# A change to a kernel

A Trainium2 kernel in Tile for eight cores. Each change is traced through the code before it is run; then its result is given, and at the end why.

## The inputs

From the reference program:

~~~python
D_MODEL = 1024
BATCH = 1
SEQ = 256
DEPTH = 2
CTX_LEN = 256
GRID_W = 64
N_MIXERS = 2
N_HEADS = 8
HEAD_DIM = 64
V_DIM = 2 * HEAD_DIM
QK_WIDTH = N_HEADS * 2 * HEAD_DIM
V_WIDTH = N_HEADS * V_DIM
ROPE_THETA = 10000.0
ROPE_PAIRS = HEAD_DIM // 4
N_FOURIER_GROUPS = 4
FOURIER_GROUP = D_MODEL // N_FOURIER_GROUPS
D_FF = 2816
N_MOD = 9
Q_BLOCK = 128
EPS = 1e-6
N_ATTN_LAYERS = (DEPTH + N_MIXERS - 1) // N_MIXERS
N_FOURIER_LAYERS = DEPTH // N_MIXERS
kernel_name = "hybrid_diffattn_fnet_macaron_dit_block"
_drawn_inputs = setup_float32
def setup_float32(seed: int = 0) -> dict:
    key = jax.random.key(0)
    ks = jax.random.split(key, 24)
    nrm = jax.random.normal
    f32 = jnp.float32
    NA, NF = N_ATTN_LAYERS, N_FOURIER_LAYERS
    return {
        "x": nrm(ks[0], (BATCH, SEQ, D_MODEL), f32),
        "c": nrm(ks[1], (BATCH, D_MODEL), f32),
        "ctx": nrm(ks[2], (BATCH, CTX_LEN, D_MODEL), f32),
        "c_ctx": nrm(ks[3], (D_MODEL,), f32),
        "norm_g": 1.0 + 0.05 * nrm(ks[4], (DEPTH, 3, D_MODEL), f32),
        "w_mod": 0.5 * nrm(ks[5], (DEPTH, D_MODEL, N_MOD * D_MODEL), f32) * D_MODEL ** -0.5,
        "b_mod": 0.01 * nrm(ks[6], (DEPTH, N_MOD * D_MODEL), f32),
        "ffn1_w_gu": nrm(ks[7], (DEPTH, D_MODEL, 2 * D_FF), f32) * D_MODEL ** -0.5,
        "ffn1_w_d": nrm(ks[8], (DEPTH, D_FF, D_MODEL), f32) * D_FF ** -0.5,
        "ffn2_w_gu": nrm(ks[9], (DEPTH, D_MODEL, 2 * D_FF), f32) * D_MODEL ** -0.5,
        "ffn2_w_d": nrm(ks[10], (DEPTH, D_FF, D_MODEL), f32) * D_FF ** -0.5,
        "attn_w_qkv": nrm(ks[11], (NA, D_MODEL, 2 * QK_WIDTH + V_WIDTH), f32) * D_MODEL ** -0.5,
        "attn_w_o": nrm(ks[12], (NA, V_WIDTH, D_MODEL), f32) * V_WIDTH ** -0.5,
        "attn_q_g": 1.0 + 0.05 * nrm(ks[13], (NA, HEAD_DIM), f32),
        "attn_k_g": 1.0 + 0.05 * nrm(ks[14], (NA, HEAD_DIM), f32),
        "attn_lam_q1": 0.1 * nrm(ks[15], (NA, HEAD_DIM), f32),
        "attn_lam_k1": 0.1 * nrm(ks[16], (NA, HEAD_DIM), f32),
        "attn_lam_q2": 0.1 * nrm(ks[17], (NA, HEAD_DIM), f32),
        "attn_lam_k2": 0.1 * nrm(ks[18], (NA, HEAD_DIM), f32),
        "attn_sub_g": 1.0 + 0.05 * nrm(ks[19], (NA, V_DIM), f32),
        "fourier_w": nrm(ks[20], (NF, D_MODEL, D_MODEL), f32) * D_MODEL ** -0.5,
    }
def setup_float32(seed=0):
    import zlib
    import numpy as np
    out = dict(_drawn_inputs(seed))
    spreads = {}
    factors = {'norm_g': 2.694,
     'b_mod': 3.318,
     'attn_q_g': 8.0,
     'attn_k_g': 8.0,
     'attn_lam_q1': 6.559,
     'attn_lam_k1': 8.0,
     'attn_lam_q2': 6.974,
     'attn_lam_k2': 8.0,
     'attn_sub_g': 4.837}
    for name, (base, spread) in spreads.items():
        noise = np.random.default_rng([zlib.crc32(name.encode()), seed]).standard_normal(out[name].shape)
        drawn = base * np.exp(spread * noise) if base else spread * noise
        out[name] = __import__('jax').numpy.asarray(drawn.astype(out[name].dtype))
    for name, factor in factors.items():
        out[name] = (out[name] * factor).astype(out[name].dtype)
    return out
def setup_inputs():
    return {k: jnp.asarray(v).astype(jnp.bfloat16) for k, v in setup_float32(0).items()}
~~~

## The kernel

This version passes the check below. Parts that the changes do not touch are left out, as marked.

~~~python
import math
import numpy as np
import ml_dtypes
import concourse.bass as bass
from concourse import mybir
A8 = ("core_a", "core_b", "hbm")
ALU = mybir.AluOpType
AF = mybir.ActivationFunctionType
AX = mybir.AxisListType
F32, F16, BF, I32 = mybir.dt.float32, mybir.dt.float16, mybir.dt.bfloat16, mybir.dt.int32
GRP = [list(range(8))]
FF = 352
MT = ((0, 128), (128, 128), (256, 96))
def input_shard_spec():
    return {
        "c": (None, A8),
        "c_ctx": (A8,),
        "w_mod": (None, A8, None),
        "ffn1_w_d": (None, A8, None),
        "ffn2_w_d": (None, A8, None),
        "attn_w_o": (None, A8, None),
        "fourier_w": (None, None, A8),
    }
def _consts():
    n = np.arange(256)
    ang = 2 * np.pi * np.outer(n, n) / 256
    C = (np.cos(ang) / 16).reshape(2, 128, 256).transpose(1, 0, 2).reshape(128, 512)
    S = (np.sin(ang) / 16).reshape(2, 128, 256).transpose(1, 0, 2).reshape(128, 512)
    ident = np.eye(128)
    perm = np.zeros((128, 128))
    for p in range(128):
        perm[p ^ 16, p] = 1.0
    k16 = np.concatenate([ident, perm, C, S, -S], axis=1).astype(np.float16)
    blk = np.kron(np.eye(2), np.ones((64, 64))) / 64
    kbf = np.concatenate([ident, blk, np.full((128, 128), 1 / 1024), np.full((128, 128), 1 / 128)], axis=1)
    kbf = kbf.astype(ml_dtypes.bfloat16)
    rows = np.repeat(np.arange(4, dtype=np.float32), 64)
    cols = np.tile(np.arange(64, dtype=np.float32), 4)
    inv = (10000.0 ** (-(np.arange(16, dtype=np.float32) / 16))).astype(np.float32)
    a = np.concatenate([rows[:, None] * inv, cols[:, None] * inv], axis=-1).reshape(256, 2, 16)
    cos, sin = np.cos(a), np.sin(a)
    ct = np.zeros((128, 256), np.float32)
    st = np.zeros((128, 256), np.float32)
    for p in range(128):
        ax, hh, i = (p // 32) % 2, (p // 16) % 2, p % 16
        ct[p] = cos[:, ax, i]
        st[p] = sin[:, ax, i] * (-1.0 if hh == 0 else 1.0)
    kf = np.concatenate([ct, st], axis=1).astype(np.float32)
    return k16, kbf, kf
def kernel(tc, ins, outs):
    nc = tc.nc
    V, S, P, T, Y = nc.vector, nc.scalar, nc.gpsimd, nc.tensor, nc.sync
    ET = mybir.EngineType
    NOSYNC = mybir.DependencyInfo(mybir.DependencyClass.NoSync, mybir.DependencyReason.DATA)
    SYNC = mybir.DependencyInfo(mybir.DependencyClass.Sync, mybir.DependencyReason.DATA)
    c16, cbf, cf = _consts()
    d16, dbf, dfl = nc.inline_tensor(c16, name="k16"), nc.inline_tensor(cbf, name="kbf"), nc.inline_tensor(cf, name="kfl")
    pid = Y.partition_id()
    with tc.sbuf_pool(name="sb", bufs=1) as sb, tc.sbuf_pool(name="wk", bufs=2) as wk, tc.psum_pool(name="ps", bufs=1) as ps, tc.manual_schedule(engines={ET.PE, ET.Activation, ET.DVE, ET.SP, ET.Pool}):
        def bank(tag, bufs, dt=F32):
            return ps.tile([128, 512] if dt == F32 else [128, 1024], dt, tag=tag, bufs=bufs, name=tag)
        def gu_bank(dt=F32):
            return bank("gu", 3, dt)
        def dn_bank(dt=F32):
            return bank("dn", 3, dt)
        def sm_bank(dt=F32):
            return bank("sm", 2, dt)
        MW = {"m0": 32, "m1": 64, "m2": 24, "m3": 72}
        groups = [g.split() for g in "m0 m1 | p0 p1 h0 p0 p1 h1 h0 | h1 m2 p0 p1 | h0 h1 m3 p0 | h0 p1 h1 p0 | h0 s0 p1 h1 s1 | f h0 h1 | q0 q1 o0 o1".split("|")]
        loads = []
        last = {}
        paced = [0]
        def ld(out, in_, after=None):
            i = Y.dma_start(out=out, in_=in_)
            if paced[0]:
                tc.add_manual_dep(i.ins, loads[-paced[0]].ins.name, SYNC, reason="pace")
            if after is not None:
                tc.add_manual_dep(i.ins, after.ins.name, SYNC, reason="pace")
            loads.append(i)
            return i
        craw = sb.tile([128, 2], BF, name="craw")
        doh = nc.inline_tensor(np.repeat(np.eye(8, dtype=np.float32), 128, axis=0), name="doh")
        dsel = nc.inline_tensor(np.tile(np.eye(16), (8, 1)).astype(np.float16), name="dsel")
        wm0 = sb.tile([128, 9216], BF, tag="wm", name="wm0")
        k16 = sb.tile([128, 1792], F16, name="k16s")
        kbf = sb.tile([128, 512], BF, name="kbfs")
        kfl = sb.tile([128, 512], F32, name="kfls")
        id16, perm16 = k16[:, 0:128], k16[:, 128:256]
        idbf, blk64, on1024, on128 = kbf[:, 0:128], kbf[:, 128:256], kbf[:, 256:384], kbf[:, 384:512]
        xt = [wk.tile([128, 1024], BF, tag="rv", bufs=4, name=f"xt{g}") for g in range(4)]
        xo = sb.tile([64, 1024], BF, name="xo")
        bm = sb.tile([72, 2, 128], BF, name="bm")
        ng = sb.tile([48, 128], BF, name="ng")
        tok = [ins["ctx"][0][0:128, :], ins["ctx"][0][128:256, :], ins["x"][0][0:128, :], ins["x"][0][128:256, :]]
        wgu, wd = {}, {}
        def ld_gu(l, f, parts=1):
            w = sb.tile([128, 8, 2, FF], BF, name=f"wgu{l}{f}")
            wgu[l, f] = w
            n = 8 // parts
            out = []
            for j in range(2):
                src = ins[f"ffn{f}_w_gu"][l][:, bass.ds(pid * FF + j * 2816, FF)].rearrange("(k p) f -> p k f", p=128)
                for q in range(parts):
                    out.append(lambda o=w[:, q * n:(q + 1) * n, j, :], s=src[:, q * n:(q + 1) * n, :], **kw: ld(o, s, **kw))
            return out
        def ld_d(l, f, **kw):
            w = sb.tile([128, 3, 1024], BF, name=f"wd{l}{f}")
            ld(w[:, 0:2, :], ins[f"ffn{f}_w_d"][l][0:256, :].rearrange("(k p) f -> p k f", p=128), **kw)
            ld(w[0:96, 2, :], ins[f"ffn{f}_w_d"][l][256:352, :])
            wd[l, f] = w
        S.dma_start(out=craw[:, 0:1], in_=ins["c"][0].rearrange("(p o) -> p o", o=1))
        S.preload_act_table(AF.Silu)
        Y.dma_start(out=craw[:, 1:2], in_=ins["c_ctx"].rearrange("(p o) -> p o", o=1))
        ld(wm0[:, 0:2048], ins["w_mod"][0][:, 0:2048])
        ld(xt[0][:], tok[0])
        ld(k16[:, 0:256], d16[:, 0:256])
        S.dma_start(out=ng[:], in_=ins["norm_g"].rearrange("l j (a p) -> (l j a) p", p=128))
        S.dma_start(out=bm[:], in_=ins["b_mod"].rearrange("l (b p) -> b l p", p=128))
        S.dma_start(out=kbf[:], in_=dbf[:, :])
        ld(xt[1][:], tok[1])
        gu01 = ld_gu(0, 1, 2)
        eps = sb.tile([128, 1], F32, name="eps")
        V.memset(eps[:], 1e-6)
        mhalf = sb.tile([128, 1], F32, name="mhalf")
        V.memset(mhalf[:], -0.5)
        epsr = sb.tile([1, 128], F32, name="epsr")
        V.memset(epsr[:], 1e-6)
        ones1 = sb.tile([1, 128], F32, name="ones1")
        V.memset(ones1[:], 1.0)
        wz = sb.tile([128, 128], F16, name="wz")
        V.memset(wz[:], 0.0)
        def warm(n, tile=None):
            tile = sm_bank() if tile is None else tile
            for _ in range(n):
                T.matmul(tile[:, 0:128], lhsT=wz[:], rhs=wz[:], start=True, stop=True)
        def rsqrt(out, v, w, name):
            t = wk.tile([128, w], F32, tag=f"rs_t{w}", name=name + "t")
            u = wk.tile([128, w], F32, tag=f"rs_u{w}", name=name + "u")
            V.tensor_scalar(out.bitcast(I32), v.bitcast(I32), -0.5, float(0x5F1FFFF9), ALU.mult, ALU.add)
            yield
            V.tensor_tensor(t[:], out, out, ALU.mult)
            yield
            V.scalar_tensor_tensor(u[:], t[:], -0.703952253, v, ALU.mult, ALU.mult)
            yield
            V.scalar_tensor_tensor(out, u[:], 0.703952253 * 2.38924456, out, ALU.add, ALU.mult)
            yield
            V.tensor_tensor(t[:], out, out, ALU.mult)
            yield
            V.scalar_tensor_tensor(u[:], t[:], -0.5, v, ALU.mult, ALU.mult)
            yield
            V.scalar_tensor_tensor(out, u[:], 1.5, out, ALU.add, ALU.mult)
        RC = 0.4464307894023197
        def rsqrt2(out, v, w):
            t = wk.tile([128, w], F32, tag=f"rs_t{w}", name="rt_")[0:out.shape[0], :]
            V.tensor_scalar(out.bitcast(I32), v.bitcast(I32), -0.5, 1596981248.0, ALU.mult, ALU.add)
            yield
            V.tensor_tensor(t, out, out, ALU.mult)
            yield
            V.tensor_tensor(t, t, v, ALU.mult)
            yield
            V.scalar_tensor_tensor(t, t, -3.1110840511271336, t, ALU.add, ALU.mult)
            yield
            V.scalar_tensor_tensor(out, t, 4.351175813981286, out, ALU.add, ALU.mult)
            yield
        def run(*gens):
            gens = list(gens)
            while gens:
                for g in list(gens):
                    if next(g, StopIteration) is StopIteration:
                        gens.remove(g)
        def late(g, n):
            for _ in range(n):
                yield
            yield from g
        opened = []
        def out_tile(kind):
            c = kind[0]
            if c == "p":
                return wk.tile([128, 8, 128], F16, tag="rv", bufs=4, name="rv")
            if c == "h":
                return wk.tile([128, 8, 8, 16], F16, tag="hall", bufs=4, name="hall")
            if c == "m":
                return sb.tile([128, 8, MW[kind]], F32, name="mr" + kind)
            if c == "s":
                return wk.tile([128, 1], F32, tag="rft", name="rft")
            if c == "q":
                return wk.tile([128, 1024], F16, tag="rv", bufs=4, name="rq")
            if c == "f":
                return sb.tile([128, 8, 2, 16], F16, name="fr")
            return wk.tile([128, 1024], BF, tag="xr", name="oall")
        def view(kind, t):
            if kind[0] == "h":
                return t[:].rearrange("p r a t -> p r (a t)")
            if kind[0] == "f":
                return t[:].rearrange("p a h t -> p a (h t)")
            return t[:]
        def open_next():
            if not groups or opened:
                return
            kinds = groups.pop(0)
            ts = [out_tile(k) for k in kinds]
            vs = [view(k, t) for k, t in zip(kinds, ts)]
            cm = tc.collective(replica_groups=GRP, shared_outs=vs, sems=len(kinds), stream="g" + str(len(groups) % 4))
            cc = cm.__enter__()
            opened.append((list(zip(kinds, ts, vs, cc.sems)), cm, cc))
        def exchange(kind, in_):
            open_next()
            members, cm, cc = opened[0]
            k2, t, o, sem = members.pop(0)
            assert k2 == kind, (k2, kind)
            c = kind[0]
            pat = dict(rearrange="R p S f -> S p R f") if c in "pf" else dict(rearrange="R (S t) f -> S (R t) f") if c == "q" else dict(repeat="R p f -> S (R p) f" if c in "os" else "R p f -> S p R f")
            inc = cc.remote_dma_broadcast_einops(o, in_, remote_sem=sem, **pat)
            cc.wait_inc(sem, inc, acquire=[o])
            if not members:
                opened.pop()
                cm.__exit__(None, None, None)
                open_next()
            return t
        wms = [wm0]
        cs = sb.tile([128, 2], F16, name="cs")
        S.activation(cs[:], craw[:], AF.Silu)
        cop = {}
        cz = sb.tile([128, 32], F16, name="cz")
        P.memset(cz[:], 0.0)
        S.copy(cz[:, 0:1], cs[:, 0:1])
        def mods_partial(l, b0, b1, nv, name, stream, mk=None):
            n = b1 - b0
            pm = (mk or sm_bank)()
            for b in range(b0, b1):
                T.matmul(pm[:, (b - b0) * nv:(b - b0 + 1) * nv], lhsT=wms[l][:, b * 128:(b + 1) * 128], rhs=cs[:, 0:nv], start=True, stop=True)
            mine = sb.tile([128, n * nv], F32, name=name + "p")
            cop[name] = V.tensor_copy(mine[:], pm[:, 0:n * nv])
            return exchange(stream, mine[:])
        def mods_tail(l, n, n1):
            pm = gu_bank()
            mine = sb.tile([128, n], F32, name="m1p")
            for b in range(n):
                T.matmul(pm[:, b:b + 32], lhsT=wms[l][:, b * 128:(b + 1) * 128], rhs=cz[:], start=True, stop=True)
                if b == n1:
                    yield
            yield
            V.tensor_copy(mine[:], pm[:, 0:n])
            yield exchange("m3", mine[:])
        bt = sb.tile([128, 2, 72], F32, name="bt")
        gt = sb.tile([128, 2, 3, 8], F32, name="gt")
        md = {(0, 0): sb.tile([128, 9, 8], F32, name="md00"), (0, 1): sb.tile([128, 9, 8], F32, name="md01"), (1, 0): sb.tile([128, 9, 8], F32, name="md10")}
        md16 = {}
        coef = {}
        def mods_finish(l, every, b0, b1, nv):
            n = b1 - b0
            tot = sb.tile([128, n * nv], F32, name=f"mt{l}{b0}")
            last["tot"] = V.tensor_reduce(tot[:], every[:].rearrange("p r f -> p f r"), AX.X, ALU.add)
            for v in reversed(range(nv)):
                V.tensor_tensor(md[l, v][:].rearrange("p k a -> p (k a)")[:, b0:b1], tot[:].rearrange("p (n v) -> p n v", v=nv)[:, :, v], bt[:, l, b0:b1], ALU.add)
        def mod_ab(l, v, j):
            a = sb.tile([128, 8], F32, name=f"ca{l}{v}{j}")
            last["ab"] = V.scalar_tensor_tensor(a[:], md[l, v][:, 3 * j + 1, :], 1.0, gt[:, l, j, :], ALU.add, ALU.mult)
            coef[l, v, j] = (a, md[l, v][:, 3 * j, :])
        def mod_b16(l, j, vs):
            W = 32 if len(vs) == 1 else 2
            t = sb.tile([128, 8, W], F16, name=f"sh{l}{j}")
            if W > 2:
                P.memset(t[:], 0.0)
            for i, v in enumerate(vs):
                V.tensor_scalar(t[:, :, i], md[l, v][:, 3 * j, :], 16.0 if (l, j) == (1, 1) else 1.0, None, ALU.mult)
            md16[l, j] = t
        def mod_gate(l, v, j):
            if j == 1:
                coef[l, v, "g", j] = md[l, v][:, 5, :]
            else:
                g = sb.tile([128, 8], F32, name=f"cg{l}{v}{j}")
                last["cg"] = V.tensor_scalar(g[:], md[l, v][:, 3 * j + 2, :], 8.0 if (l, j) == (0, 0) else 0.5, None, ALU.mult)
                coef[l, v, "g", j] = g[:]
        ss = [sb.tile([128, 1], F32, name=f"ss{g}") for g in range(4)]
        r0 = [sb.tile([128, 1], F32, name=f"r0{g}") for g in range(4)]
        xT = {}
        def stat(g, eng):
            junk = wk.tile([128, 1024], F16, tag="junk", name="junk")
            if eng is S:
                S.activation(junk[:], xt[g][:], AF.Square, scale=1 / 32, accum_out=ss[g][:])
            else:
                V.scalar_tensor_tensor(junk[:], xt[g][:], 1 / 1024, xt[g][:], ALU.mult, ALU.mult, accum_out=ss[g][:])
            P.tensor_scalar(ss[g][:], ss[g][:], 1e-6, None, ALU.add)
            P.tensor_tensor(r0[g][:], ss[g][:], mhalf[:], ALU.pow)
        def stat0():
            junk = wk.tile([128, 1024], F16, tag="junk", name="junk")
            sa = sb.tile([128, 1], F32, name="sa")
            S.activation(junk[:, 0:512], xt[0][:, 0:512], AF.Square, scale=1 / 32, accum_out=sa[:])
            V.scalar_tensor_tensor(junk[:, 512:1024], xt[0][:, 512:1024], 1 / 1024, xt[0][:, 512:1024], ALU.mult, ALU.mult, accum_out=ss[0][:])
            V.scalar_tensor_tensor(ss[0][:], ss[0][:], 1e-6, sa[:], ALU.add, ALU.add)
            run(rsqrt2(r0[0][:], ss[0][:], 1))
        def xnorm_v(g):
            xr = wk.tile([128, 1024], F16, tag="xr", name="xr")
            V.tensor_scalar(xr[:], xt[g][:], r0[g][:], RC if g == 0 else 1.0, ALU.mult, ALU.mult)
            return xr
        xrs = {}
        def xnorm(g, split=False):
            xr = xrs.pop(g) if g in xrs else xnorm_v(g)
            pxs = [dn_bank(F16), dn_bank(F16)] if split else [dn_bank(F16)] * 2
            for a in range(8):
                T.transpose(pxs[a // 4][:, a * 128:(a + 1) * 128], xr[:, a * 128:(a + 1) * 128], id16)
            xT[g] = pxs
        h0 = [wk.tile([128, 8, 8, 16], F16, tag="hall", bufs=4, name=f"h0{g}").rearrange("p r a t -> p (r a t)").rearrange("p (a q) -> p a q", a=8) for g in range(4)]
        def h0_evac(g, eng):
            a_, b_ = coef[0, 1 if g < 2 else 0, 0]
            for a in KO:
                src = xT[g][a // 4][:, a * 128:(a + 1) * 128]
                if eng is V or (eng is None and a < 4):
                    V.tensor_scalar(h0[g][:, a, :], src, a_[:, a:a + 1], b_[:, a:a + 1], ALU.mult, ALU.add)
                else:
                    S.activation(h0[g][:, a, :], src, AF.Identity, bias=b_[:, a:a + 1], scale=a_[:, a:a + 1])
        KO = (0, 4, 1, 5, 2, 6, 3, 7)
        wp = gu_bank()
# ... lines 315 to 318 left out
        warm(8, wp)
        pb = sm_bank(BF)
        T.transpose(pb[:, 144:192], ng[:], idbf[0:48, 0:48])
        for l in range(2):
# ... lines 323 to 325 left out
        warm(16, wp)
        xnorm(0, True)
        stat(1, S)
        gu01[0](after=cop["m00"])
        gu01[1]()
        gu01[2]()
        gu01[3]()
        ld(xt[2][:], tok[2])
        ld(wm0[:, 2048:4096], ins["w_mod"][0][:, 2048:4096])
        ld(wm0[:, 4096:6144], ins["w_mod"][0][:, 4096:6144])
        ld(xt[3][:], tok[3])
        ld_d(0, 1)
        for g in range(4):
            ld(xo[g * 16:(g + 1) * 16, :], (ins["ctx"][0] if g < 2 else ins["x"][0])[bass.ds(pid * 16 + (g % 2) * 128, 16), :])
        wq = sb.tile([128, 8, 3, 128], BF, name="wq")
        def loads_2(after):
          for j in (1, 2, 0):
            ld(wq[:, :, j, :], ins["attn_w_qkv"][0][:, bass.ds(pid * 128 + j * 1024, 128)].rearrange("(k p) f -> p k f", p=128), after=after if j == 1 else None)
          for j_, nm in enumerate(("attn_q_g", "attn_k_g")):
            for hf in range(2):
                Y.dma_start(out=qkg[hf * 64:(hf + 1) * 64, j_:j_ + 1], in_=ins[nm][0].rearrange("(p o) -> p o", o=1))
          ld(kfl[:], dfl[:, :])
          ld(wm0[:, 6144:9216], ins["w_mod"][0][:, 6144:9216])
          Y.dma_start(out=sg[:], in_=ins["attn_sub_g"][0].rearrange("(p o) -> p o", o=1))
          for j_, nm in enumerate(("attn_lam_q1", "attn_lam_k1", "attn_lam_q2", "attn_lam_k2")):
            Y.dma_start(out=lamv[:, j_, :], in_=ins[nm][:, :])
          ld(wo[:], ins["attn_w_o"][0])
          paced[0] = 2
        qkg = sb.tile([128, 2], BF, name="qkg")
        sg = sb.tile([128, 1], BF, name="sg")
        lamv = sb.tile([1, 4, 64], BF, name="lamv")
        wo = sb.tile([128, 1024], BF, name="wo")
        gu11, gu12 = [], []
        def late_loads(after):
# ... lines 360 to 364 left out
            wm1 = sb.tile([128, 9216], BF, tag="wm", name="wm1")
# ... lines 366 to 371 left out
        def loads_3():
            gu11[1](after=last["xr"])
            gu11[2]()
            ld(k16[:, 256:1792], d16[:, 256:1792])
            ld(wf[:], ins["fourier_w"][0].rearrange("(g k p) f -> p g k f", g=4, p=128))
            gu12.extend(ld_gu(1, 2, 2))
        def loads_4():
            ld_d(1, 1, after=last["cg"])
            paced[0] = 3
            gu12[0]()
            paced[0] = 2
        def loads_5():
            gu12[1](after=last["sl"])
            gu12[2]()
            gu12[3]()
        wf = sb.tile([128, 4, 2, 128], BF, name="wf")
        oh = sb.tile([128, 8], F32, name="oh")
        sel = sb.tile([128, 16], F16, name="sel")
        own5 = sb.tile([128, 1], F32, name="own5")
        warm(6, wp)
        mods_finish(0, m00, 0, 16, 2)
        mod_ab(0, 1, 0)
        h0_evac(0, None)
        xrs[1] = xnorm_v(1)
        mod_ab(0, 0, 0)
        bg = []
        def tick(n=1):
            for _ in range(n):
                if bg and next(bg[0], StopIteration) is StopIteration:
                    bg.pop(0)
        def flush():
            while bg:
                tick()
        def gu_mm(mi, rhs, l, f, mid=None):
            m0, mw = MT[mi]
            pg = gu_bank()
            for j in range(2):
                for i, k in enumerate(KO):
                    T.matmul(pg[0:mw, j * 128:(j + 1) * 128], lhsT=wgu[l, f][:, k, j, m0:m0 + mw], rhs=rhs(k), start=(i == 0), stop=(i == 7))
                if j == 0 and mid is not None:
                    mid()
            return pg
        def gu_vec(act, mi, pg, bias=None):
            mw = MT[mi][1]
            sl = wk.tile([128, 128], F32, tag="sl", bufs=3, name="sl")
            if bias is None:
                S.activation(sl[0:mw, :], pg[0:mw, 0:128], AF.Silu)
                V.scalar_tensor_tensor(act[0:mw, mi, :], pg[0:mw, 128:256], 0.0625, sl[0:mw, :], ALU.mult, ALU.mult)
            else:
                last["sl"] = S.activation(sl[0:mw, :], pg[0:mw, 0:128], AF.Silu, bias=bias[0:mw, mi:mi + 1])
                V.scalar_tensor_tensor(act[0:mw, mi, :], pg[0:mw, 128:256], bias[0:mw, 3 + mi:4 + mi], sl[0:mw, :], ALU.add, ALU.mult)
        def ffn_gu(rhs, l, f, between=()):
            act = wk.tile([128, 3, 128], F16, tag="act", bufs=3, name="act")
            between = list(between)
            for mi in range(3):
                gu_vec(act, mi, gu_mm(mi, rhs, l, f))
                if between:
                    b = between.pop(0)
                    if b is not None:
                        b()
            return act
        def ffn_bias2(l, f, j, mk):
            pm = mk()
            for jj in range(2):
                for mi, (m0, mw) in enumerate(MT):
                    c = jj * 3 + mi
                    for k in range(8):
                        T.matmul(pm[0:mw, c * 32:c * 32 + 32], lhsT=wgu[l, f][:, k, jj, m0:m0 + mw], rhs=md16[l, j][:, k, :], start=(k == 0), stop=(k == 7))
            yield
            t = sb.tile([128, 6], F32, name=f"gb{l}{f}")
            for c0, c1, mw in ((0, 2, 128), (2, 3, 96), (3, 5, 128), (5, 6, 96)):
                V.tensor_scalar(t[0:mw, c0:c1], pm[0:mw, c0 * 32:c1 * 32:32], 1.0, None, ALU.mult)
            yield t
        def ffn_bias(l, f, j, mk):
            b = ffn_bias2(l, f, j, mk)
            next(b)
            return next(b)
        def down(act, w, kts, gate, stream, mid=None, mk=None):
            part = wk.tile([128, 8, 8, 16], F16, tag="part", bufs=3, name="part")
            pds = [(mk or dn_bank)(), (mk or dn_bank)()]
            n = len(kts)
            early = [(h, i) for h in range(2) for i in range(n - 1)]
            for h, i in early + [(0, n - 1), (1, n - 1)]:
                mi, mw = kts[i]
                if i == n - 1 and h == 0 and mid is not None:
                    mid()
                for q in range(4):
                    T.matmul(pds[h][:, q * 128:(q + 1) * 128], lhsT=w(mi, mw, h * 4 + q), rhs=act(mi, mw), start=(i == 0 and q == 0), stop=(i == n - 1 and q == 3))
            flush()
            for a in range(4):
                S.activation(part[:, :, a, :], pds[0][:, a * 128:(a + 1) * 128].rearrange("p (s t) -> p s t", s=8), AF.Identity, scale=gate[:, a:a + 1])
            V.tensor_tensor(part[:].rearrange("p s a t -> p a s t")[:, 4:8], pds[1][:].rearrange("p (a s t) -> p a s t", a=4, s=8), gate[:, 4:8, None, None].to_broadcast([128, 4, 8, 16]), ALU.mult)
            return exchange("p" + stream, part[:].rearrange("p s a t -> p s (a t)"))
        def ffn_down(act, l, f, gate, stream, mid=None):
            return down(lambda mi, mw: act[0:mw, mi, :], lambda mi, mw, a: wd[l, f][0:mw, mi, a * 128:(a + 1) * 128], [(i, m[1]) for i, m in enumerate(MT)], gate, stream, mid)
        def resid_sum(rv, xr):
            psu = sm_bank()
            for r in range(8):
                T.matmul(psu[:, 0:128], lhsT=id16, rhs=rv[:, r, :], start=(r == 0), stop=(r == 7))
            last["xr"] = V.tensor_tensor(xr[:].rearrange("p a t -> p (a t)"), xr[:].rearrange("p a t -> p (a t)"), psu[:, 0:128], ALU.add)
        st = ("0", "1")
        acts = [None] * 4
        hA = [None] * 4
        def rms_mm(pm, sq):
            T.matmul(pm, lhsT=epsr[:], rhs=ones1[:, 0:16], start=True, stop=False)
            for a in range(8):
                T.matmul(pm, lhsT=on1024, rhs=sq[:, a, :], start=False, stop=(a == 7))
        def normA(g):
            a_, b_ = coef[0, 1 if g < 2 else 0, 1]
            resid_sum(rvs[g], xres[g])
            sq = wk.tile([128, 8, 16], BF, tag="sq", bufs=3, name="sq")
            S.activation(sq[:], xres[g][:], AF.Square)
            xa = wk.tile([128, 8, 16], F32, tag="xaf", name="xaf")
            V.tensor_tensor(xa[:], xres[g][:], a_[:, :, None].to_broadcast([128, 8, 16]), ALU.mult)
            yield
            pm = sm_bank()
            rr = wk.tile([128, 16], F32, tag="rr", bufs=3, name="rr")
            for a in range(8):
                T.matmul(pm[:, 0:16], lhsT=on1024, rhs=sq[:, a, :], start=(a == 0), stop=(a == 7))
            S.activation(rr[:], pm[:, 0:16], AF.Ln, bias=eps[:])
            S.activation(rr[:], rr[:], AF.Exp, scale=-0.5)
            yield
            V.tensor_tensor(xa[:], xa[:], rr[:, None, :].to_broadcast([128, 8, 16]), ALU.mult)
            xs = wk.tile([128, 8, 16], F16, tag="xa", bufs=3, name="xs")
            last["xs"] = V.tensor_tensor(xs[:], xa[:], b_[:, :, None].to_broadcast([128, 8, 16]), ALU.add)
            hA[g] = exchange("h" + st[g % 2], xs[:].rearrange("p a t -> p (a t)"))
        rvs = [None] * 4
        xres = []
        def own_rows():
            po = sm_bank(BF)
            for a in range(8):
                T.transpose(po[:, a * 64:(a + 1) * 64], xo[:, a * 128:(a + 1) * 128], idbf[0:64, 0:64])
            for g in range(4):
                t = sb.tile([128, 8, 16], F32, name=f"xres{g}")
                V.tensor_copy(t[:], po[:, 0:512].rearrange("p (a q) -> p a q", a=8)[:, :, g * 16:(g + 1) * 16])
                xres.append(t)
        mm = {}
        def m01_send():
            mm["01"] = mods_partial(0, 16, 48, 2, "m01", "m1")
        gf = sb.tile([128, 2, 2], F32, name="gf")
        qkg16 = sb.tile([128, 2], F16, name="qkg16")
        def qk_gains():
            pgx = sm_bank()
            T.matmul(pgx[:, 0:2], lhsT=id16, rhs=qkg16[:], start=True, stop=True)
            T.matmul(pgx[:, 2:4], lhsT=perm16, rhs=qkg16[:], start=True, stop=True)
            V.tensor_copy(gf[:].rearrange("p s j -> p (s j)"), pgx[:, 0:4])
            V.tensor_scalar(gf[:, :, 0], gf[:, :, 0], 0.125, None, ALU.mult)
        lp = sb.tile([1, 2, 64], F32, name="lp")
        ls = sb.tile([1, 2], F32, name="ls")
        le = sb.tile([1, 2], F32, name="le")
        nl = sb.tile([1, 1], F32, name="nl")
        sgs = sb.tile([128, 1], F32, name="sgs")
        def lam_1():
            V.tensor_tensor(lp[:], lamv[:, 0::2, :], lamv[:, 1::2, :], ALU.mult)
            V.tensor_reduce(ls[:], lp[:], AX.X, ALU.add)
            V.tensor_scalar(sgs[:], sg[:], 0.8, None, ALU.mult)
        stat(2, S)
        acts[0] = wk.tile([128, 3, 128], F16, tag="act", bufs=3, name="act")
        pgs = [gu_bank() for _ in range(3)]
        for j, ks in ((0, KO), (1, (0, 1, 2, 3)), (1, (4, 5, 6, 7))):
            if ks[0] == 4:
                xnorm(1)
                h0_evac(1, V)
            for mi, (m0, mw) in enumerate(MT):
                for k in ks:
                    T.matmul(pgs[mi][0:mw, j * 128:(j + 1) * 128], lhsT=wgu[0, 1][:, k, j, m0:m0 + mw], rhs=h0[0][:, k, :], start=(k == 0), stop=(k == 7))
        for mi in range(3):
            gu_vec(acts[0], mi, pgs[mi])
        xrs.update({2: xnorm_v(2)})
        acts[1] = ffn_gu(lambda k: h0[1][:, k, :], 0, 1, between=(lambda: (stat(3, S), xnorm(2), h0_evac(2, V)), lambda: (m01_send(), loads_2(cop["m01"]), xrs.update({3: xnorm_v(3)})), lambda: xnorm(3)))
        acts[2] = ffn_gu(lambda k: h0[2][:, k, :], 0, 1, between=(lambda: h0_evac(3, V),))
        mods_finish(0, mm["01"], 16, 48, 2)
        for v in (1, 0):
            mod_gate(0, v, 0)
            mod_ab(0, v, 1)
        mod_gate(0, 0, 1)
        na = [normA(g) for g in range(4)]
        gb = {}
        rvs[0] = ffn_down(acts[0], 0, 1, coef[0, 1, "g", 0], st[0])
        acts[3] = ffn_gu(lambda k: h0[3][:, k, :], 0, 1, between=(lambda: V.tensor_copy(qkg16[:], qkg[:]), None, own_rows))
        S.preload_act_table_set("natural_log_exp_and_others")
        qk_gains()
        rvs[1] = ffn_down(acts[1], 0, 1, coef[0, 1, "g", 0], st[1])
        next(na[0])
        lam_1()
        rvs[2] = ffn_down(acts[2], 0, 1, coef[0, 0, "g", 0], st[0], lambda: run(na[0]))
        next(na[1])
        rvs[3] = ffn_down(acts[3], 0, 1, coef[0, 0, "g", 0], st[1])
        run(na[1])
        ctab = sb.tile([128, 2, 2, 256], F32, name="ctab")
        def rope_tab(s):
            for j in range(2):
                V.tensor_scalar(ctab[:, s, j, :], kfl[:, s * 256:(s + 1) * 256], gf[:, s, j:j + 1], None, ALU.mult)
        S.activation(le[:], ls[:], AF.Exp)
        V.scalar_tensor_tensor(nl[:], le[:, 1:2], -0.2, le[:, 0:1], ALU.add, ALU.subtract)
        qk = sb.tile([128, 2, 256], F16, name="qk")
        kc = sb.tile([128, 256], F16, name="kc")
        vtok = sb.tile([128, 4, 128], F16, name="vtok")
        def proj(g):
            pk = dn_bank()
            js = (1, 2) if g < 2 else (0, 1, 2)
            for j in js:
                for k in range(8):
                    T.matmul(pk[:, j * 128:(j + 1) * 128], lhsT=wq[:, k, j, :], rhs=hA[g][:, :, k, :], start=(k == 0), stop=(k == 7))
            return pk
        def qkv(g, pk):
            n0 = 1 if g < 2 else 0
            nn = 2 - n0
            t0 = (g % 2) * 128
            W = nn * 128
            r16 = wk.tile([128, 2, 128], F16, tag="r16", bufs=3, name="r16")
            sq = wk.tile([128, 2, 128], BF, tag="hsq", bufs=3, name="hsq")
            if g < 3:
                S.activation(sq[:, n0:2, :], pk[:, n0 * 128:256].rearrange("p (j t) -> p j t", t=128), AF.Square)
            V.tensor_copy(r16[:, n0:2, :], pk[:, n0 * 128:256].rearrange("p (j t) -> p j t", t=128))
            if g == 3:
                S.activation(sq[:, n0:2, :], pk[:, n0 * 128:256].rearrange("p (j t) -> p j t", t=128), AF.Square)
            vT = wk.tile([128, 128], F16, tag="vT", bufs=3, name="vT")
            S.copy(vT[:], pk[:, 256:384])
            yield
            if g >= 2:
                psw = gu_bank()
                T.matmul(psw[:, 0:256], lhsT=perm16, rhs=r16[:].rearrange("p j t -> p (j t)"), start=True, stop=True)
            pm = sm_bank()
            T.matmul(pm[:, 0:W], lhsT=blk64, rhs=sq[:, n0:2, :].rearrange("p j t -> p (j t)"), start=True, stop=True)
            yield
            r = wk.tile([128, 2, 128], F32, tag="hr", name="hr")
            rf = r[:, n0:2, :].rearrange("p j t -> p (j t)")
            S.activation(rf, pm[:, 0:W], AF.Ln, bias=eps[:])
            S.activation(rf, rf, AF.Exp, scale=-0.5)
            if g >= 2:
                if g == 3:
                    warm(10)
                m1 = wk.tile([128, 2, 128], F32, tag="m1", name="m1")
                m2 = wk.tile([128, 2, 128], F32, tag="m2", name="m2")
                P.tensor_tensor(m1[:], r16[:], ctab[:, 0, :, t0:t0 + 128], ALU.mult)
                V.tensor_tensor(m2[:], psw[:, 0:256].rearrange("p (j t) -> p j t", j=2), ctab[:, 1, :, t0:t0 + 128], ALU.mult)
                yield
                V.tensor_tensor(m1[:], m1[:], m2[:], ALU.add)
                yield
                V.tensor_tensor(qk[:, :, t0:t0 + 128], m1[:], r[:], ALU.mult)
            else:
                V.scalar_tensor_tensor(kc[:, t0:t0 + 128], r16[:, 1, :], gf[:, 0, 1:2], r[:, 1, :], ALU.mult, ALU.mult)
            yield
            pv = gu_bank(F16) if g < 2 else sm_bank(F16)
            T.transpose(pv[:, 0:128], vT[:], id16)
            S.copy(vtok[:, g, :], pv[:, 0:128])
        pq = sb.tile([128, 8, 2, 128], F16, name="pq")
        def fold(s, mk):
            pps = []
            for mt in range(2):
                pp = mk()
                pps.append(pp)
                for kt in range(2):
                    o = 256 + s * 512 + kt * 256 + mt * 128
                    T.matmul(pp[:].rearrange("p (g f) -> p g f", g=4), lhsT=k16[:, o:o + 128], rhs=wf[:, :, kt, :], start=(kt == 0), stop=(kt == 1))
            yield
            V.tensor_copy(pq[:, 0::2, s, :], pps[0][:].rearrange("p (g f) -> p g f", g=4))
            S.copy(pq[:, 1::2, s, :], pps[1][:].rearrange("p (g f) -> p g f", g=4))
        pks = [proj(0)]
        next(na[2])
        rope_tab(0)
        warm(8, gu_bank())
        next(na[2])
        next(na[3])
        warm(8, gu_bank())
        run(na[2])
        next(na[3])
        rope_tab(1)
        pks.append(proj(1))
        run(na[3])
        q0, q1 = [qkv(g, pks[g]) for g in range(2)]
        mm["02"] = mods_partial(0, 48, 72, 1, "m02", "m2", gu_bank)
        late_loads(cop["m02"])
        next(q0)
        next(q1)
        pks.append(proj(2))
        q2 = qkv(2, pks[2])
        next(q2)
        next(q0)
        next(q1)
        next(q0)
        next(q1)
        run(q0, q1)
        pks.append(proj(3))
        next(q2)
        q3 = qkv(3, pks[3])
        warm(8, gu_bank())
        next(q3)
        mods_finish(0, mm["02"], 48, 72, 1)
        mod_ab(0, 0, 2)
        mod_gate(0, 0, 2)
        mod_b16(0, 2, (0,))
        next(q3)
        run(q2, q3)
        pnl = sm_bank()
        T.matmul(pnl[:, 0:1], lhsT=ones1[:], rhs=nl[:], start=True, stop=True)
        nlam = sb.tile([128, 1], F32, name="nlam")
        V.tensor_copy(nlam[:], pnl[:, 0:1])
        es, dg = {}, {}
        def scores(qb, c):
            pS = dn_bank() if (qb, c) == (1, 1) else gu_bank()
            q_ = qk[c * 64:(c + 1) * 64, 0, qb * 128:(qb + 1) * 128]
            T.matmul(pS[:, 0:256], lhsT=q_, rhs=kc[c * 64:(c + 1) * 64, :], start=True, stop=True)
            T.matmul(pS[:, 256:512], lhsT=q_, rhs=qk[c * 64:(c + 1) * 64, 1, :], start=True, stop=True)
            nm = wk.tile([128, 1], F32, tag="nm", bufs=4, name="nm")
            V.tensor_reduce(nm[:], pS[:], AX.X, ALU.max, negate=True)
            yield
            e = wk.tile([128, 512], F16, tag="e", bufs=4, name="e")
            z = wk.tile([128, 1], F32, tag="z", bufs=4, name="z")
# ... lines 682 to 684 left out
            r = wk.tile([128, 1], F32, tag="rz", bufs=4, name="rz")
            V.reciprocal(r[:], z[:])
            d = wk.tile([128, 128], F16, tag="dg", bufs=4, name="dg")
# ... lines 688 to 692 left out
        on, pTs, aTs, pOs, ros = {}, {}, {}, {}, {}
        def att_t(qb):
            pT = [sm_bank(), sm_bank()] if qb == 0 else [dn_bank(), dn_bank()]
            for c in range(2):
                for kb in range(4):
                    T.matmul(pT[kb // 2][:, (kb % 2) * 128:(kb % 2 + 1) * 128], lhsT=es[qb, c][:, kb * 128:(kb + 1) * 128], rhs=dg[qb, c][:], start=(c == 0 and kb % 2 == 0), stop=(c == 1 and kb % 2 == 1))
            aT = wk.tile([128, 512], F16, tag="aT", name="aT")
            S.copy(aT[:, 0:256], pT[0][:, 0:256])
            V.tensor_copy(aT[:, 256:512], pT[1][:, 0:256])
            aTs[qb] = aT
        def att_pv(qb):
            pO = gu_bank()
            for kb in range(4):
                T.matmul(pO[:, 0:128], lhsT=vtok[:, kb, :], rhs=aTs[qb][:, kb * 128:(kb + 1) * 128], start=(kb == 0), stop=(kb == 3))
            osq = wk.tile([128, 128], BF, tag="osq", name="osq")
            S.activation(osq[:], pO[:, 0:128], AF.Square)
            pOs[qb] = pO, osq
        def att_rms(qb):
            pm = sm_bank()
            T.matmul(pm[:, 0:128], lhsT=on128, rhs=pOs[qb][1][:], start=True, stop=True)
            ro = wk.tile([128, 128], F32, tag="ro", name="ro")
            S.activation(ro[:], pm[:, 0:128], AF.Ln, bias=eps[:])
            S.activation(ro[:], ro[:], AF.Exp, scale=-0.5)
            t = wk.tile([128, 128], F16, tag="on", name="on")
            V.scalar_tensor_tensor(t[:], pOs[qb][0][:, 0:128], sgs[:], ro[:], ALU.mult, ALU.mult)
            on[qb] = t
        def att_out(qb, mk):
            rvs[2 + qb] = down(lambda mi, mw: on[qb][:], lambda mi, mw, a: wo[:, a * 128:(a + 1) * 128], [(0, 128)], coef[0, 0, "g", 1], st[qb], mk=mk)
        run(scores(0, 0), late(scores(0, 1), 0), late(scores(1, 0), 1), late(scores(1, 1), 1))
        gb02 = ffn_bias2(0, 2, 2, dn_bank)
# ... lines 723 to 737 left out
        def none():
            pass
        rF = {}
        def normf(g):
            resid_sum(rvs[g], xres[g])
            xs = wk.tile([128, 8, 16], F16, tag="xa", bufs=3, name="xs")
            V.tensor_tensor(xs[:], xres[g][:], coef[1, 0, 1][0][:, :, None].to_broadcast([128, 8, 16]), ALU.mult)
            hA[g] = exchange("h" + st[g % 2], xs[:].rearrange("p a t -> p (a t)"))
            sq = wk.tile([128, 8, 16], BF, tag="sq", bufs=3, name="sq")
# ... lines 747 to 753 left out
            rr = wk.tile([128, 1], F32, tag="rrf", name="rrf")
            yield from rsqrt2(rr[0:16, :], pm[0:16, 0:1], 1)
            rF[g] = exchange("s" + st[g % 2], rr[0:16, :])
        def norm(g, j, l):
            resid_sum(rvs[g], xres[g])
            sq = wk.tile([128, 8, 16], BF, tag="sq", bufs=3, name="sq")
            S.activation(sq[:], xres[g][:], AF.Square)
            xa = wk.tile([128, 8, 16], F32, tag="xaf", name="xaf")
# ... lines 762 to 766 left out
            rr = wk.tile([128, 16], F32, tag="rr", bufs=3, name="rr")
            yield from rsqrt2(rr[:], pm[:, 0:16], 16)
            xs = wk.tile([128, 8, 16], F16, tag="xa", bufs=3, name="xs")
# ... lines 770 to 774 left out
        def steps(g, n=99):
            for _ in range(n):
                if next(g, StopIteration) is StopIteration:
                    break
        def ffn_layer(l, f, gate, bias, gen3=None, gen2=None, a0=none, a2=none, amid=none, b0=none, b2=none, post=none, dn=None, late2=False):
            act = [wk.tile([128, 3, 128], F16, tag="act", bufs=3, name="act") for _ in range(2)]
            def tile_of(i, mi, mid=None, end=none):
                h = hA[2 + i]
                pg = gu_mm(mi, lambda k: h[:, :, k, :], l, f, mid)
                end()
                gu_vec(act[i], mi, pg, bias)
# ... lines 786 to 788 left out
            a0()
            tile_of(0, 1, lambda: steps(e3, 1))
            steps(e3, 1)
            tile_of(0, 2, none, lambda: steps(e3))
            rvs[2] = dn(act[0], l, f, gate, st[0], amid)
            a2()
# ... lines 795 to 797 left out
            if late2:
                tile_of(1, 2, lambda: steps(e2, 1), lambda: steps(e2, 3))
            else:
                steps(e2, 1)
                tile_of(1, 2, lambda: steps(e2))
            steps(e2)
            rvs[3] = dn(act[1], l, f, gate, st[1])
            post()
        wdg = sb.tile([128, 3, 1024], F16, name="wdg")
        gbc = []
        g16 = sb.tile([128, 8], F16, name="g16")
        def gate_rows():
            V.tensor_copy(g16[:], coef[1, 0, "g", 2])
            gbc.append(wk.tile([128, 1024], F16, tag="part", bufs=3, name="gbc"))
            for h in range(2):
                pg = gu_bank()
                for q in range(4):
                    a = h * 4 + q
                    T.matmul(pg[:, q * 128:(q + 1) * 128], lhsT=g16[:, a:a + 1].to_broadcast([128, 128]), rhs=id16, start=(q == 0), stop=(q == 3))
                S.copy(gbc[0][:, h * 512:(h + 1) * 512], pg[:])
        def gate_fold(k):
            mw = MT[k][1]
            V.tensor_tensor(wdg[0:mw, k, :], wd[1, 2][0:mw, k, :], gbc[0][0:mw, :], ALU.mult)
        def down_tok(act, l, f, gate, stream, mid=None):
            part = wk.tile([128, 1024], F16, tag="part", bufs=3, name="part")
            pds = [dn_bank(), dn_bank()]
            for h, mi in ((0, 0), (0, 1), (1, 0), (1, 1), (0, 2), (1, 2)):
                mw = MT[mi][1]
                T.matmul(pds[h][:], lhsT=act[0:mw, mi, :], rhs=wdg[0:mw, mi, h * 512:(h + 1) * 512], start=(mi == 0), stop=(mi == 2))
            V.tensor_copy(part[:, 0:512], pds[0][:])
            S.copy(part[:, 512:1024], pds[1][:])
            return exchange("q" + stream, part[:])
        xhl = [sb.tile([128, 2, 8, 16], BF, name=f"xhl{i}") for i in range(2)]
        def x_split(i):
            V.tensor_copy(xhl[i][:, 0], xres[2 + i][:])
            V.tensor_tensor(xhl[i][:, 1], xres[2 + i][:], xhl[i][:, 0], ALU.subtract)
        def x_tok(i):
            ps_ = [sm_bank(), sm_bank()] if i == 0 else [gu_bank(), gu_bank()]
            for h in range(2):
                for q in range(4):
                    for s in range(2):
                        T.matmul(ps_[h][0:16, q * 128:(q + 1) * 128], lhsT=xhl[i][:, s, h * 4 + q, :], rhs=idbf, start=(q == 0 and s == 0), stop=False)
            return ps_
        psx = {}
        stores = []
        def final(i):
            for h in range(2):
                T.matmul(psx[i][h][0:16, :], lhsT=sel[:], rhs=rvs[2 + i][:, h * 512:(h + 1) * 512], start=False, stop=True)
            ot = wk.tile([16, 1024], BF, tag="junk", name="ot")
# ... lines 847 to 850 left out
            if i == 1:
                for k, t in enumerate(stores):
                    o = Y.dma_start(out=outs[0][0][k * 128:(k + 1) * 128, :], in_=t[:])
                    if k == 0:
                        tc.add_manual_dep(o.ins, lc.ins.name, SYNC, reason="after the last partials")
# ... lines 856 to 868 left out
        gb[1, 1] = sb.tile([128, 6], F32, name="gb11")
        P.memset(gb[1, 1][:], 0.0)
        def mods1_fin():
            mods_finish(1, mm["1"], 0, 72, 1)
            mod_ab(1, 0, 0)
            gu11[3](after=last["ab"])
        def mods1_rest():
            run(fold(1, gu_bank))
            mod_gate(1, 0, 0)
            for j in (1, 2):
                mod_ab(1, 0, j)
                mod_gate(1, 0, j)
                mod_b16(1, j, (0,))
            oj = sb.tile([128, 8], F32, name="oj")
            V.tensor_tensor(oj[:], oh[:], coef[1, 0, "g", 1], ALU.mult)
            last["own"] = V.tensor_reduce(own5[:], oj[:], AX.X, ALU.add)
            loads_4()
# ... lines 886 to 888 left out
        def four_proj(g):
            hc = wk.tile([128, 8, 128], F16, tag="xr", name="hc")
            hv = hA[g][:].rearrange("p r a t -> p a r t")
            V.tensor_copy(hc[:, 0:6, :].rearrange("p a (r t) -> p a r t", r=8), hv[:, 0:6])
            S.copy(hc[:, 6:8, :].rearrange("p a (r t) -> p a r t", r=8), hv[:, 6:8])
            ph = dn_bank()
            for n_, k in enumerate((0, 1, 6, 2, 3, 7, 4, 5)):
                T.matmul(ph[:, 0:256], lhsT=hc[:, k, :], rhs=pq[:, k, :, :].rearrange("p s f -> p (s f)"), start=(n_ == 0), stop=(n_ == 7))
            return ph
        def four_tok(g, ph):
            i = g - 2
            t = wk.tile([128, 256], F16, tag="hp", name="hp")
            V.tensor_scalar(t[:], ph[:, 0:256], rF[g][:], RC, ALU.mult, ALU.mult)
            for s in range(2):
                o = 256 + (0 if s == 0 else 1024) + i * 256
                T.matmul(pf[:, 0:256], lhsT=t[:, s * 128:(s + 1) * 128], rhs=k16[:, o:o + 256], start=(i == 0 and s == 0), stop=(i == 1 and s == 1))
            if i == 0:
                for k in range(8):
                    T.matmul(pf[:, 0:1], lhsT=pq[:, k, 0, :], rhs=md16[1, 1][:, k, 0:1], start=False, stop=False)
# ... lines 908 to 918 left out
        fo = sb.tile([128, 8, 2, 16], F16, name="fo")
# ... lines 920 to 925 left out
        rr = wk.tile([128, 32], F32, tag="rr2", name="rr2")
        xaf, xsq = [], []
        for g in (2, 3):
# ... lines 929 to 931 left out
            sq = wk.tile([128, 8, 16], BF, tag="sq", bufs=3, name="sq")
# ... lines 933 to 935 left out
        for g in (2, 3):
            for a in range(8):
                T.matmul(pm[:, (g - 2) * 16:(g - 1) * 16], lhsT=on1024, rhs=xsq[g - 2][:, a, :], start=False, stop=(a == 7 and g == 3))
            xa = wk.tile([128, 8, 16], F32, tag="xaf", name="xaf")
# ... lines 940 to 945 left out
        for g in (2, 3):
            xs = wk.tile([128, 8, 16], F16, tag="xa", bufs=3, name="xs")
# ... lines 948 to 958 left out
~~~

## The check

Each version is built for the chip and then run in the instruction-level simulator with its race detector on. The run must end, and the outputs must be finite and agree with the reference within bounds. A version can fail by a data race, a semaphore race, a deadlock, NaN or inf, wrong values, a read of memory that it has not written, or a refusal by the build. The simulator fills memory that was never written with NaN and refuses most reads of bytes that still belong to an earlier tile. Tile gives a tile its slot at its first write; tiles of one tag take their slots in the order in which the code first writes them, while other ready work may be reordered; a deadlock over slots is found when the kernel is built.

## Change 1, to the kernel above

~~~diff
--- before.py
+++ after.py
@@ -87,7 +87,7 @@
         kfl = sb.tile([128, 512], F32, name="kfls")
         id16, perm16 = k16[:, 0:128], k16[:, 128:256]
         idbf, blk64, on1024, on128 = kbf[:, 0:128], kbf[:, 128:256], kbf[:, 256:384], kbf[:, 384:512]
-        xt = [wk.tile([128, 1024], BF, tag="rv", bufs=4, name=f"xt{g}") for g in range(4)]
+        xt = [wk.tile([128, 1024], BF, tag="rv", bufs=4, name=f"xt{g}") for g in range(3)] + [sb.tile([128, 1024], BF, name="xt3")]
         xo = sb.tile([64, 1024], BF, name="xo")
         bm = sb.tile([72, 2, 128], BF, name="bm")
         ng = sb.tile([48, 128], BF, name="ng")
@@ -525,21 +525,20 @@
             V.tensor_tensor(lp[:], lamv[:, 0::2, :], lamv[:, 1::2, :], ALU.mult)
             V.tensor_reduce(ls[:], lp[:], AX.X, ALU.add)
             V.tensor_scalar(sgs[:], sg[:], 0.8, None, ALU.mult)
-        stat(2, S)
         acts[0] = wk.tile([128, 3, 128], F16, tag="act", bufs=3, name="act")
         pgs = [gu_bank() for _ in range(3)]
         for j, ks in ((0, KO), (1, (0, 1, 2, 3)), (1, (4, 5, 6, 7))):
-            if ks[0] == 4:
+            if ks == (0, 1, 2, 3):
                 xnorm(1)
-                h0_evac(1, V)
+                h0_evac(1, None)
             for mi, (m0, mw) in enumerate(MT):
                 for k in ks:
                     T.matmul(pgs[mi][0:mw, j * 128:(j + 1) * 128], lhsT=wgu[0, 1][:, k, j, m0:m0 + mw], rhs=h0[0][:, k, :], start=(k == 0), stop=(k == 7))
         for mi in range(3):
             gu_vec(acts[0], mi, pgs[mi])
-        xrs.update({2: xnorm_v(2)})
-        acts[1] = ffn_gu(lambda k: h0[1][:, k, :], 0, 1, between=(lambda: (stat(3, S), xnorm(2), h0_evac(2, V)), lambda: (m01_send(), loads_2(cop["m01"]), xrs.update({3: xnorm_v(3)})), lambda: xnorm(3)))
-        acts[2] = ffn_gu(lambda k: h0[2][:, k, :], 0, 1, between=(lambda: h0_evac(3, V),))
+        stat(2, S)
+        acts[1] = ffn_gu(lambda k: h0[1][:, k, :], 0, 1, between=(lambda: xrs.update({2: xnorm_v(2)}), lambda: (xnorm(2), h0_evac(2, V)), lambda: (m01_send(), loads_2(cop["m01"]), stat(3, S))))
+        acts[2] = ffn_gu(lambda k: h0[2][:, k, :], 0, 1, between=(lambda: xrs.update({3: xnorm_v(3)}), lambda: (xnorm(3), h0_evac(3, V))))
         mods_finish(0, mm["01"], 16, 48, 2)
         for v in (1, 0):
             mod_gate(0, v, 0)
~~~

### Trace

1. The diff, in order.
   - `xt`: the first three stay on `wk` tag `rv` (bufs 4); `xt3` becomes its own `sb` tile, 2048 bytes per partition.
   - `stat(2, S)` moves behind the three `gu_vec(acts[0], …)` calls. `xnorm(1)` moves ahead of the `(0, 1, 2, 3)` pass and is followed by `h0_evac(1, None)`, which touches one `dn` bank and a `hall` slot.
   - `acts[1]` callbacks: `xnorm_v(2)`; then `xnorm(2)` and `h0_evac(2, V)`; then `m01_send`, `loads_2`, `stat(3, S)`.
   - `acts[2]` callbacks: `xnorm_v(3)`; then `xnorm(3)` and `h0_evac(3, V)`.

2. Who writes `xt3` before `stat(3, S)`? `ld(xt[3][:], tok[3])` still does, through the same list index. The list has 3 + 1 = 4 entries. Adding up the printed tiles (four `wgu` at 11264 bytes, four `wd` at 6144, `wm` at 18432, the rest smaller) gives under 200 KiB, against about 208 KiB usable, so 2 KiB fits.

3. Slots of `rv`. `xt0` to `xt2` take slots 0 to 2. The last `m1` exchange opens the group `p0 p1 h0 p0 p1 h1 h0`, whose four `p` tiles take slot 3 fresh, then slots 0, 1 and 2. Their last readers are `xnorm_v(0)`, `xnorm_v(1)` and `xnorm_v(2)`. The last of these is in the first callback of `acts[1]`, before `m01_send`. No `rv` slot depends on `stat(3)` or `xnorm_v(3)`.

4. Can S and V both read one bank in `h0_evac(1, None)`? `xnorm(1)` without split gives `[dn_bank(F16)] * 2`: one 2 KiB bank holding all eight transposes. KO makes V (a = 0) and S (a = 4) alternate on it. The Trainium skill's PSUM page says that reads by two engines of one bank and quadrant collide even at disjoint columns. Tile, however, serializes any same-bank pair of two engines within a tensor, so the eight reads become a chain. `qkv` relies on the same serialization when S squares `pk` while V copies it. This costs time, not order. The operands are legal: fp16 PSUM reads, `[128,1]` scale and bias, SBUF output.

5. Is everything `xnorm(1)` needs ready earlier? `xrs[1] = xnorm_v(1)` stands before it, and `coef[0, 1, 0]` comes from `mod_ab(0, 1, 0)`. `dn` has three banks: group 0 took two and group 1 takes the third. Group 2 reuses the first after `h0_evac(0, None)`, and group 3 the second. No bank waits on a later instruction.

6. Accumulation in `pgs`. The first trip is j = 0 over KO, with start at k = 0 and stop at k = 7. Then come j = 1 with k 0–3 and j = 1 with k 4–7. The start at j = 1 clears the bank's bits, but j = 0 is complete and its data stays. The transposes now between them are in `dn`, so they cannot clear `gu` bits.

7. Does DVE or ScalarE wait on something behind it? `stat(2, S)` writes `ss[2]`; Pool makes `r0[2]`; V's `xnorm_v(2)` follows `gu_vec` of `acts[1]` mi = 0. Then PE transposes after mi = 1, and V evacuates `h0[2]`. `acts[2]` reads `h0[2]` only afterwards. For tag `xr` (two slots), xr2 needs the group 0 transposes done and xr3 those of group 1; both are earlier.

8. Could Pool block? `stat(3)`'s Pool operations now follow the group opening. Suppose the opening claims slots on Pool. `hall` first writes run `h0[0]`, `h0[1]`, `h0[2]`, then the group's three tiles: slot 3 free, then those of `h0[0]` and `h0[1]`. The readers of both are PE matmuls of `acts[0]` and of `acts[1]` through mi = 2, all issued before `m01_send`. Nothing there needs `r0[3]`, so Pool goes on.

9. `h0[3]` then falls on the slot of `h0[2]`, read through `acts[2]` mi = 2, while its evacuation is coded after mi = 1. Does V block PE? The mi = 2 matmuls need the `gu` bank of `acts[1]` mi = 2, whose `gu_vec` precedes. `xnorm(3)` on PE needs xr3, written by V before that evacuation. PE proceeds, the slot frees, and V continues.

10. `m01_send` sets `cop["m01"]` before `loads_2(cop["m01"])` evaluates it. `wm0` columns 2048 to 6144 are loaded beforehand for blocks 16–47, and `mods_finish` still follows. The exchange order m0, m1, then p and h is unchanged on all cores.

11. Forecast: no fault emerges. The riskiest new access is the alternating S and V read of one `dn` bank, closed by Tile's same-bank serialization. Next is `stat(3)` on Pool behind the group opening, closed by `hall` having one free slot and two whose readers precede. The internals of the collective opening remain a small uncertainty.

Verdict before the run: it passes the check (chance of passing: 85 in 100).

### Result

The version passed the check.

## Why change 1 passed

A near version deadlocked:

~~~text
concourse.bass_interp.DeadlockException: Deadlock detected!
Tile rv_530 (needed by I-534, InstRemoteDMABroadcastHostgenTriggerAnt from kernel.py::204) is waiting for a slot of tag 'rv' (without tag= or offset=, a tile's tag is its name) of pool 'wk' (bufs=4); all of that tag's slots are held by rv_526, rv_527, rv_529, xt3_115.
If the tiles on a line above must be live at the same time, raise bufs= for their tag or give some of them another tag.
Core 0, ins I-535, InstRegisterAlu from kernel.py::204 deadlocked waiting for instruction I-534, InstRemoteDMABroadcastHostgenTriggerAnt from kernel.py::204 to start in instruction I-535
[cut]
~~~

From that version to this one:

~~~diff
--- before.py
+++ after.py
@@ -88,5 +88,5 @@
         id16, perm16 = k16[:, 0:128], k16[:, 128:256]
         idbf, blk64, on1024, on128 = kbf[:, 0:128], kbf[:, 128:256], kbf[:, 256:384], kbf[:, 384:512]
-        xt = [wk.tile([128, 1024], BF, tag="rv", bufs=4, name=f"xt{g}") for g in range(4)]
+        xt = [wk.tile([128, 1024], BF, tag="rv", bufs=4, name=f"xt{g}") for g in range(3)] + [sb.tile([128, 1024], BF, name="xt3")]
         xo = sb.tile([64, 1024], BF, name="xo")
         bm = sb.tile([72, 2, 128], BF, name="bm")
~~~

Four `p` tiles of tag `rv` (`bufs=4`) are claimed when the `m1` exchange, the last of its group, makes `open_next()` open `p0 p1 h0 p0 p1 h1 h0`. That happens inside `m01_send()`, which the change places just ahead of `stat(3, S)`; `xnorm_v(3)` comes in the next callback.

The line that keeps this right is `range(3)] + [sb.tile([128, 1024], BF, name="xt3")]`. Only `xt0` to `xt2` hold `rv` slots, the fourth is free, and their last reader, `xnorm_v(2)`, is coded before `m01_send()`.

The near version differs in that line alone. Its message lists `rv_526, rv_527, rv_529, xt3_115` as holders and `rv_530` as waiting, needed by I-534. Three `p` tiles got slots and the fourth needs that of `xt3`. That slot is freed only after `xnorm_v(3)`, which needs `r0[3]` from the Pool operations of `stat(3)`. These likely queue behind I-534; the message names neither Pool nor the readers of `xt3`.

In the kernel before the change all four `xt` shared `rv`, but `stat(3, S)` stood in the callback before `m01_send()`, so `r0[3]` did not wait behind the opening.

The rule is in the message: all four slots were held by live tiles.

On a chip. No chip run of this version is shown, and a pass in the simulator leaves that open.

The trace in hindsight. Step 3 decided it: it placed the four `p` tiles on the free slot and the slots of `xt0` to `xt2`, and found that none depends on `stat(3)` or `xnorm_v(3)`. Step 8 tested the Pool order that likely closes the near version's cycle. 

Step 8's "Suppose the opening claims slots on Pool" was a supposition. The message confirms that a broadcast trigger needs `rv_530`'s slot; it does not name the engine. Step 2's sum was rough; the build accepted the space. The pass also settles the `hall` doubt of steps 8 and 9 for the simulator.

To carry over. When a statistic that the last reader of a tile needs is moved behind the opening of a collective, count the slots of the tag that the opening claims, and check that no holder's last reader needs work queued after it.
